# A change to a kernel

A Trainium2 kernel in raw Bass for eight cores. Each change is traced through the code before it is run; then its result is given, and at the end why.

## The inputs

From the reference program:

~~~python
D_MODEL = 1024
BATCH = 8
SEQ = 4096
DEPTH = 1
DEC_BATCH = 128
DEC_SEQ = 1
HEAD_DIM = 64
SWA_HEADS = 8
SWA_KV_HEADS = 2
SWA_GROUP = SWA_HEADS // SWA_KV_HEADS
WINDOW = 128
SWA_BLOCK = WINDOW
N_MEM = 256
MEM_HEADS = 4
RNN_WIDTH = 256
RNN_BLOCKS = 4
RNN_BLOCK_DIM = RNN_WIDTH // RNN_BLOCKS
CONV_WIDTH = 4
RG_C = 8.0
D_FF = 2816
EPS = 1e-6
NEG = -1e30
Q_SWA = SWA_HEADS * HEAD_DIM
KV_SWA = SWA_KV_HEADS * HEAD_DIM
Q_MEM = MEM_HEADS * HEAD_DIM
D_IN = Q_SWA + 2 * KV_SWA + Q_MEM + 2 * RNN_WIDTH
D_MIX = Q_SWA + Q_MEM + RNN_WIDTH
IN_SPLITS = (Q_SWA, Q_SWA + KV_SWA, Q_SWA + 2 * KV_SWA, Q_SWA + 2 * KV_SWA + Q_MEM,
             Q_SWA + 2 * KV_SWA + Q_MEM + RNN_WIDTH)
def setup_inputs(seed: int = 0) -> dict:
    key = jax.random.key(seed)
    ks = jax.random.split(key, 40)
    nrm = lambda k, shape, scale=1.0: scale * jax.random.normal(k, shape, jnp.float32)
    gain = lambda k: 1.0 + nrm(k, (DEPTH, D_MODEL), 0.02)
    a_init = jax.random.uniform(ks[30], (DEPTH, RNN_WIDTH), jnp.float32, 0.9, 0.999)
    sig = a_init ** (1.0 / RG_C)
    rg_lambda = jnp.log(sig) - jnp.log1p(-sig)
    return {
        'x_prompt': nrm(ks[0], (BATCH, SEQ, D_MODEL)),
        'x_sample': nrm(ks[1], (DEC_BATCH, DEC_SEQ, D_MODEL)),
        'mem_prompt': nrm(ks[2], (BATCH, N_MEM, D_MODEL)),
        'cache_swa_k': nrm(ks[3], (DEPTH, DEC_BATCH, WINDOW, SWA_KV_HEADS, HEAD_DIM)),
        'cache_swa_v': nrm(ks[4], (DEPTH, DEC_BATCH, WINDOW, SWA_KV_HEADS, HEAD_DIM)),
        'cache_mem_k': nrm(ks[5], (DEPTH, DEC_BATCH, N_MEM, MEM_HEADS, HEAD_DIM)),
        'cache_mem_v': nrm(ks[6], (DEPTH, DEC_BATCH, N_MEM, MEM_HEADS, HEAD_DIM)),
        'state_conv': nrm(ks[7], (DEPTH, DEC_BATCH, CONV_WIDTH - 1, RNN_WIDTH)),
        'state_rglru_h': nrm(ks[8], (DEPTH, DEC_BATCH, RNN_WIDTH), 0.5),
        'ln_ffn1_pre': gain(ks[9]),
        'ln_ffn1_post': gain(ks[10]),
        'w_ffn1_in': nrm(ks[11], (DEPTH, D_MODEL, 2 * D_FF), D_MODEL ** -0.5),
        'w_ffn1_out': nrm(ks[12], (DEPTH, D_FF, D_MODEL), D_FF ** -0.5),
        'ln_mix_pre': gain(ks[13]),
        'ln_mix_post': gain(ks[14]),
        'w_in': nrm(ks[15], (DEPTH, D_MODEL, D_IN), D_MODEL ** -0.5),
        'w_out': nrm(ks[16], (DEPTH, D_MIX, D_MODEL), D_MIX ** -0.5),
        'swa_sinks': nrm(ks[17], (DEPTH, SWA_HEADS), 0.5),
        'conv_w': nrm(ks[18], (DEPTH, CONV_WIDTH, RNN_WIDTH), CONV_WIDTH ** -0.5),
        'conv_b': nrm(ks[19], (DEPTH, RNN_WIDTH), 0.01),
        'rg_wa': nrm(ks[20], (DEPTH, RNN_BLOCKS, RNN_BLOCK_DIM, RNN_BLOCK_DIM), RNN_BLOCK_DIM ** -0.5),
        'rg_ba': nrm(ks[21], (DEPTH, RNN_BLOCKS, RNN_BLOCK_DIM), 0.01),
        'rg_wx': nrm(ks[22], (DEPTH, RNN_BLOCKS, RNN_BLOCK_DIM, RNN_BLOCK_DIM), RNN_BLOCK_DIM ** -0.5),
        'rg_bx': nrm(ks[23], (DEPTH, RNN_BLOCKS, RNN_BLOCK_DIM), 0.01),
        'rg_lambda': rg_lambda,
        'ln_mem': gain(ks[24]),
        'w_mem_kv': nrm(ks[25], (DEPTH, D_MODEL, 2 * Q_MEM), D_MODEL ** -0.5),
        'ln_ffn2_pre': gain(ks[26]),
        'ln_ffn2_post': gain(ks[27]),
        'w_ffn2_in': nrm(ks[28], (DEPTH, D_MODEL, 2 * D_FF), D_MODEL ** -0.5),
        'w_ffn2_out': nrm(ks[29], (DEPTH, D_FF, D_MODEL), D_FF ** -0.5),
    }
~~~

## The kernel

This version passes the check below. Parts that the changes do not touch are left out, as marked.

~~~python
import numpy as np
import concourse.bass as bass
import concourse.mybir as mybir
from concourse.bass_utils import run_bass_kernel_spmd
F32 = mybir.dt.float32
BF16 = mybir.dt.bfloat16
AF = mybir.ActivationFunctionType
ALU = mybir.AluOpType
AX = mybir.AxisListType
D = 1024
T = 4096
DFF = 2816
NFC = 22
NT = 512
NTILES = T // NT
EPS = 1e-6
NEG = -1e30
NCORES = 8
DB = 16
S = NTILES
RING = 15
EARLY = 6
class Sig:
    def __init__(self, nc, name, book):
        self.sem = nc.alloc_semaphore(name)
        self.at = book.setdefault(name, {})
        self.counting = book["counting"]
        self.n = 0
        self.held = {}
    def then_inc(self, ins, key, by=1):
        ins.then_inc(self.sem, by)
        self.n += by
        assert not self.counting or key not in self.at, key
        self.at[key] = self.n
    def wait_ge(self, eng, key):
        if self.counting and key not in self.at:
            return
        v = self.at[key]
        if self.held.get(id(eng), 0) < v:
            self.held[id(eng)] = v
            eng.wait_ge(self.sem, v)
class Banks:
    def __init__(self):
        self.freed = {}
    def claim(self, pe, b, *freed_by):
        for sig, event in self.freed.get(b, ()):
            sig.wait_ge(pe, event)
        self.freed[b] = freed_by
        return b
def emit(nc, book):
    def din(name, shape):
        return nc.dram_tensor(name, shape, F32, kind="ExternalInput").ap()
    def dout(name, shape):
        return nc.dram_tensor(name, shape, F32, kind="ExternalOutput").ap()
# ... lines 55 to 82 left out
    def sb(name, shape, dt=F32):
        return nc.alloc_sbuf_tensor(name, shape, dt)
# ... lines 85 to 89 left out
    xn = [sb("xn%d" % i, [128, D], BF16) for i in range(2)]
    xnT = [sb("xnT%d" % i, [128, 8, NT], BF16) for i in range(2)]
# ... lines 92 to 108 left out
    P = sb("P", [128, 4, 256], BF16)
    PT = sb("PT", [128, 1024], BF16)
# ... lines 111 to 148 left out
    ps = nc.alloc_psum_tensor("ps", [128, 7, 512], F32)
    psb = nc.alloc_psum_tensor("psb", [128, 1024], BF16)
    def sig(name):
        s = Sig(nc, name, book)
        sigs[name] = s
        return s
# ... lines 155 to 160 left out
    rgc_dve = sig("rgc_dve")
    xs_in = sig("xs_in")
    x_in = [[sig("x_in%d%d" % (a, s)) for s in range(4)] for a in range(2)]
    y_out = [[sig("y_out%d%d" % (a, s)) for s in range(4)] for a in range(2)]
    x_s_in = sig("x_s_in")
    y_s_out = sig("y_s_out")
    slab_in = [sig("slab_in%d" % i) for i in range(RING)]
    cast_in = [sig("cast_in%d" % i) for i in range(RING)]
    scr_out = [sig("scr_out%d" % i) for i in range(4)]
    scr_made = [sig("scr_made%d" % i) for i in range(4)]
    ss_done = sig("ss_done")
    var_done = sig("var_done")
    rstd_done = sig("rstd_done")
    xn_done = sig("xn_done")
    tr_mm = sig("tr_mm")
    xnT_done = sig("xnT_done")
    gate_mm = sig("gate_mm")
    up_mm = sig("up_mm")
    gate_done = sig("gate_done")
    th_done = sig("th_done")
    up_done = sig("up_done")
    out_mm = sig("out_mm")
    slab_used = sig("slab_used")
    ytmp_done = sig("ytmp_done")
    res_done = sig("res_done")
    proj_mm = sig("proj_mm")
    proj_act = sig("proj_act")
    proj_dve = sig("proj_dve")
    hist = sig("hist")
    qk_mm = sig("qk_mm")
    max_done = sig("max_done")
# ... lines 192 to 210 left out
    def f_points(fi, ti):
        return [("F", fi, ti, t) for t in range(31)]
    POINTS = f_points(0, 0) + [("MEM", 0, 0, 0)] + [("MP", 0, 0, g) for g in range(16)]
    for ti in range(NTILES):
# ... lines 215 to 222 left out
    POINT_NO = {p: n for n, p in enumerate(POINTS)}
    AT = {p: [] for p in POINTS}
    def weave(slots, ti, qk_at, after, rnn_at):
        for u in range(12):
            for ev, d in zip(("pv", "pt", "nz", "qk"), after):
                AT[slots[qk_at[u] + d]].append((ev, ti, u))
        for c in range(2):
            for ev, d in zip(("cv", "ub", "rr", "ri", "sq", "iu", "sc", "so"), rnn_at[c]):
                AT[slots[d]].append((ev, ti, c))
    DENSE = ([0, 2, 4, 6, 9, 11, 13, 15, 18, 20, 22, 24], (4, 3, 1, 0), ((1, 3, 5, 7, 8, 9, 10, 12), (12, 13, 14, 16, 17, 19, 20, 21)))
    LOOSE = ([5 * u for u in range(12)], (5, 4, 1, 0), ((8, 9, 11, 12, 13, 16, 18, 21), (33, 34, 36, 37, 38, 41, 43, 46)))
    for ti in range(2):
        weave(f_points(0, ti + 1), ti, *DENSE)
    for ti in range(2, NTILES - 1):
        weave(f_points(1, ti - 1) + f_points(0, ti + 1), ti, *LOOSE)
    weave(f_points(1, NTILES - 2), NTILES - 1, *DENSE)
    def norm(square, scale, transpose, *key):
        AT[square].append(("pre",) + key)
        AT[scale].append(("px",) + key)
        AT[transpose].append(("tr",) + key)
    for ti in range(NTILES):
        after = ("MO", 0, ti - 1, 0) if ti else ("MEM", 0, 0, 0)
# ... lines 245 to 256 left out
        else:
            norm(("MO", 0, ti - 1, 1), ("MO", 0, ti - 1, 2), ("MO", 0, ti - 1, 3), "mx", ti, 3)
        for s in range(4):
            AT["MO", 0, ti, s + 1].append(("post", "mx", ti, s))
        if ti < NTILES - 1:
            mp = [("MP", 0, ti + 1, g) for g in range(16)]
            norm(("MO", 0, ti, 3), ("MO", 0, ti, 4), mp[2], "f2", ti, 0)
            norm(("MO", 0, ti, 4), mp[0], mp[4], "f2", ti, 1)
            norm(mp[0], mp[1], mp[7], "f2", ti, 2)
            norm(mp[2], mp[3], mp[10], "f2", ti, 3)
        else:
            for s in range(4):
                k = ("MO", 0, ti, min(s + 2, 4))
                norm(k, k, ("F", 1, ti, 0), "f2", ti, s)
        if ti < NTILES - 2:
            for s in range(4):
                norm(*[("F", 1, ti, 5 * s + d) for d in (2, 3, 6)], "f1", ti + 2, s)
    for s in range(2):
        k = ("F", 0, 0, 22 + 2 * s)
        norm(k, k, ("F", 0, 0, 24 + 2 * s), "mem", 0, s)
    AT["MO", 0, 0, 1].append(("sktr", 0))
    AT["MO", 0, 0, 2].append(("sktr", 1))
    AT["MO", 0, 0, 4].append(("sqk", 0))
    for j, g in enumerate([0, 3, 6, 7, 9, 10, 11, 13]):
        AT["MP", 0, 1, g].append(("smtr", j))
    for q, g in enumerate([6, 9, 11, 14]):
        AT["MP", 0, 1, g].append(("smqk", q))
    AT["MP", 0, 1, 1].append(("scv", 0))
    AT["MP", 0, 1, 4].append(("srg", 0))
    AT["MP", 0, 1, 14].append(("spt", 0))
    def tanh_gate(fi, ti):
        return ti > 0 if fi == 0 else 0 < ti < NTILES - 1
    XBUF = {("f1", 0): 0, ("mx", 0): 1, ("mem", 0): 0, ("f1", 1): 0}
    b = 1
    for ti in range(NTILES):
        if ti < NTILES - 1:
            XBUF["mx", ti + 1] = b
            b = 1 - b
        XBUF["f2", ti] = b
        b = 1 - b
        if ti < NTILES - 2:
            XBUF["f1", ti + 2] = b
            b = 1 - b
    SEQ = []
    def f_pieces(fi):
        return [("i", fi, m, h) for m in range(NFC // 2) for h in range(2)] + [("o", fi, j, 0) for j in range(NFC // 2)]
    SEQ += [(0, p) for p in f_pieces(0)] + [(0, ("w", 0, h, 0)) for h in range(2)] + [(0, ("m", 0, c, 0)) for c in range(6)]
    for ti in range(NTILES):
        if ti < NTILES - 1:
            SEQ += [(ti + 1, p) for p in f_pieces(0)]
        SEQ += [(ti, ("z", 0, j, 0)) for j in range(4)]
        if ti < NTILES - 1:
            SEQ += [(ti + 1, ("m", 0, c, 0)) for c in range(6)]
        if ti == 0:
            SEQ += [(0, ("sk", 0, 0, 0))] + [(0, ("mk", 0, q, 0)) for q in range(4)] + [(0, ("sv", 0, 0, 0))] + [(0, ("mv", 0, q, 0)) for q in range(4)]
        SEQ += [(ti, p) for p in f_pieces(1)]
    SEQ_NO = {k: n for n, k in enumerate(SEQ)}
    BEHIND = [("i", 1, m, h) for m in range(NFC // 2) for h in range(2)]
    DIRECT = {}
    for n, (ti, p) in enumerate(SEQ):
        if p not in DIRECT and p not in BEHIND:
            DIRECT[p] = n
    TOUCH = sorted(DIRECT.values())
    STORED = [p for p in DIRECT if p[0] in "iomz"]
    STORED_NO = {p: j for j, p in enumerate(STORED)}
    BEHIND_NO = {p: j for j, p in enumerate(BEHIND)}
    scratch = {p: nc.dram_tensor("scr_" + "_".join(map(str, p)), [128, 2048], BF16).ap() for p in STORED + BEHIND}
    def source(p):
        kind, fi, m, h = p
        if kind == "i":
            return w_ffn_in[fi][m, h]
        if kind == "o":
            return w_ffn_out[fi][m]
        if kind in ("sk", "sv"):
            return cache_swa_k if kind == "sk" else cache_swa_v
        return {"w": w_mem_kv, "m": w_in, "z": w_out, "mk": cache_mem_k, "mv": cache_mem_v}[kind][m]
    def landed(eng, n):
        (cast_in if n in TOUCH else slab_in)[place[n]].wait_ge(eng, n)
    def in_scratch(eng, p):
        if p in BEHIND_NO:
            scr_made[BEHIND_NO[p] % 4].wait_ge(eng, p)
        else:
            scr_out[STORED_NO[p] % 4].wait_ge(eng, p)
# ... lines 340 to 349 left out
    def load_point(n):
        o = preceding.get(n)
        return min(-1 if o is None else release[o][0] + 1, first_use.get(n, 0))
    def wait_place(eng, n):
        o = preceding.get(n)
        if o is None:
            return
        _, name, event = release[o]
        sigs[name].wait_ge(eng, event)
        if o in TOUCH and SEQ[o][1] in STORED_NO:
            in_scratch(eng, SEQ[o][1])
    def slab(ti, p):
        t = ring[place[SEQ_NO[ti, p]]]
        if p[0] in "iw":
            return t.rearrange("p (k f) -> p k f", k=4)
        if p[0] in "oz":
            return t.rearrange("p (k f) -> p k f", k=2)
        if p[0] == "m":
            return t.rearrange("p (k f) -> p k f", k=8)
        if p[0] in ("sk", "sv"):
            return t.rearrange("p (b f) -> p b f", b=DB)
        return t.rearrange("p (b m f) -> p b m f", b=4, m=2)
    pre_nos = book.setdefault("pre_nos", {})
    post_nos = book.setdefault("post_nos", {})
    def pre_no(key):
        return pre_nos.setdefault(key, len(pre_nos))
    def post_no(key):
        return post_nos.setdefault(key, len(post_nos))
    def pre_before(key, d):
        no = pre_no(key) - d
        for k, v in pre_nos.items():
            if v == no:
                return k
        return None
    def small3(kind, no):
        k = (2 * no + kind) % 32 * 3
        return [small[:, k + i:k + i + 1] for i in range(3)]
    def rows(ti):
        return DB if ti == S else 128
    def x_at(ti, s):
        return x_s[:] if ti == S else x_res[:, ti % 2, s, :]
    def x_of(key):
        kind, ti, s = key
        if kind == "mem" or (kind == "f1" and 0 < ti < S):
            return xs[:]
        return x_at(ti, s)
    GAIN = {"f1": 0, "mx": 1, "f2": 2}
    PRE_GAIN = GAIN | {"mem": 3}
    def halves(t):
        return t.rearrange("p (a b) -> p a b", a=2)
    def unit(u):
        return ("swa", u // 3, u % 3) if u % 3 < 2 else ("mem", u // 3, 0)
    def unit_chunks(u):
        kind, s, j = unit(u)
        return slice(2 * j, 2 * j + 2) if kind == "swa" else slice(4, 6)
    def first_block(ti, u):
        return unit(u)[0] == "swa" and ti == 0 and unit(u)[1] == 0
    MP_GROUPS = [("k", 0)] + [("v", s) for s in range(4)] + [("q", c) for c in range(4)] + [("qm", c) for c in range(2)] + \
                [("x", c) for c in range(2)] + [("g", c) for c in range(2)]
    def mp_piece(what, c):
        if what == "q":
            return c // 2, (c % 2) * 128
        if what in ("k", "v"):
            return 2, 0 if what == "k" else 128
        return {"qm": 3, "x": 4, "g": 5}[what], c * 128
    def mo_bank(ti, s):
        return s % 3 * 2 if ti != S and ti > 0 else s % 2 * 2
    def mp_bank(ti, g):
        return (g + 2) % 6 if ti > 1 else g % 4
    MP_LAST = {0: ("q", 1), 1: ("q", 3), 2: ("v", 3), 3: ("qm", 1), 4: ("x", 1), 5: ("g", 1)}
    S_COL = {("k", 0): 0}
# ... lines 421 to 424 left out
        S_COL["x", c] = 112 + c * 16
        S_COL["g", c] = 144 + c * 16
    def pe_program(pe):
        banks = Banks()
        now = [0]
        def wait_slab(ti, p):
            n = SEQ_NO[ti, p]
            first_use.setdefault(n, now[0])
            landed(pe, n)
        def done_with(ti, p, by, event):
            release[SEQ_NO[ti, p]] = (now[0], {id(s): k for k, s in sigs.items()}[id(by)], event)
        def transposes(kind, ti, s):
            key = (kind, ti, s)
            pn = rows(ti)
            no = pre_no(key)
            banks.claim(pe, "psb", (xnT_done, key))
            xn_done.wait_ge(pe, key)
            for kc in range(8):
                m = pe.transpose(out=psb[:, kc * 128:kc * 128 + pn], in_=xn[no % 2][0:pn, kc * 128:(kc + 1) * 128], identity=ident[0:pn, 0:pn])
            tr_mm.then_inc(m, key)
        def qk(ti, u):
            kind, s, j = unit(u)
            for b in (4, 5):
                banks.claim(pe, b, (exp_done, (ti, u, 3)))
            tc = slice(s * 128, (s + 1) * 128)
            if kind == "swa":
                if u == 0:
                    for c in range(4):
                        proj_act.wait_ge(pe, (("q", c), ti))
                    proj_act.wait_ge(pe, (("k", 0), ti))
                    hist.wait_ge(pe, ("k", ti))
                k0 = s * 128 + (128 if first_block(ti, u) else 0)
                m0 = 128 if first_block(ti, u) else 0
                for kv in range(2):
                    pe.matmul(ps[:, 4 + kv, 0:512 - m0], lhsT=ident[:], rhs=mask[:].rearrange("p a b c -> p (a b c)")[:, m0:512], start=True, stop=False)
                for cl in range(2):
                    for kv in range(2):
                        pr = slice(kv * 64, (kv + 1) * 64)
                        m = pe.matmul(ps[:, 4 + kv, cl * 256:cl * 256 + s * 128 + 256 - k0], lhsT=mixT[pr, 2 * j + cl, tc], rhs=kT[pr, k0:s * 128 + 256],
                                      start=False, stop=cl == 1)
            else:
                if u == 2:
                    for c in range(2):
                        proj_act.wait_ge(pe, (("qm", c), ti))
                for cm in range(2):
                    for pm in range(2):
                        pr = slice(pm * 64, (pm + 1) * 64)
                        m = pe.matmul(ps[:, 4 + pm, cm * 256:(cm + 1) * 256], lhsT=mixT[pr, 4 + cm, tc], rhs=mkT[pr, cm, :], start=True, stop=True)
            qk_mm.then_inc(m, (ti, u))
        def p_transposes(ti, u):
            banks.claim(pe, "psb", (pt_done, (ti, u)))
            nz_done.wait_ge(pe, (ti, u))
            for blk in range(1 if first_block(ti, u) else 2):
                for h in range(4):
                    m = pe.transpose(out=psb[:, (blk * 4 + h) * 128:(blk * 4 + h + 1) * 128], in_=P[:, h, blk * 128:(blk + 1) * 128], identity=ident[:])
            pt_mm.then_inc(m, (ti, u))
        def pv(ti, u):
# ... lines 482 to 503 left out
        def gate(ti, c, gi):
            banks.claim(pe, 6, (rg_act, (ti, c, gi)))
            ub_done.wait_ge(pe, (ti, c))
            m = pe.matmul(ps[:, 6, :], lhsT=wbd[:, gi, c, :], rhs=rg_ub[:], start=True, stop=True)
            rg_mm.then_inc(m, (ti, c, gi))
        def s_key_transposes(i):
            p = ("sk", 0, 0, 0)
            wait_slab(0, p)
            banks.claim(pe, "psb", (s_act, ("kT", i)))
            for l in range(8):
                m = pe.transpose(out=psb[:, l * 128:(l + 1) * 128], in_=slab(0, p)[:, i * 8 + l, :], identity=ident[:])
            s_mm.then_inc(m, ("kT", i))
            if i == 1:
                done_with(0, p, s_mm, ("kT", 1))
        def s_qk():
            banks.claim(pe, 4, (s_act, "exp"))
            s_act.wait_ge(pe, ("kT", 1))
            s_pool.wait_ge(pe, "q_ex")
            proj_act.wait_ge(pe, (("k", 0), S))
            for bi in range(DB):
                pe.matmul(ps[:, 4, 0:128], lhsT=q_ex[:, bi, :], rhs=kT_all[:, bi, :], start=bi == 0, stop=bi == DB - 1)
            for bi in range(DB):
                m = pe.matmul(ps[:, 4, 128:129], lhsT=q_ex[:, bi, :], rhs=kT_s[:, bi:bi + 1], start=bi == 0, stop=bi == DB - 1)
            s_mm.then_inc(m, "qk")
        def s_mem_transposes(j):
            p = ("mk", 0, j // 2, 0)
            wait_slab(0, p)
            banks.claim(pe, "psb", (s_dve, ("mkT", j)))
            for l in range(2):
                for cm in range(2):
                    for mc in range(2):
                        k = l * 4 + cm * 2 + mc
                        m = pe.transpose(out=psb[:, k * 128:(k + 1) * 128], in_=slab(0, p)[:, (j % 2) * 2 + l, mc, cm * 128:(cm + 1) * 128], identity=ident[:])
            s_mm.then_inc(m, ("mkT", j))
            if j % 2:
                done_with(0, p, s_mm, ("mkT", j))
        def s_mem_qk(q):
            if q == 0:
                banks.claim(pe, 6, (s_act, "mexp"))
                s_pool.wait_ge(pe, "qm_ex")
            s_dve.wait_ge(pe, ("mkT", 2 * q + 1))
            t = mkT4[q % 2].rearrange("p (b c k) -> p b c k", b=4, c=2)
            for l in range(4):
                for cm in range(2):
                    bi = q * 4 + l
                    m = pe.matmul(ps[0:64, 6, 0:256], lhsT=qm_ex[:, cm, bi, :], rhs=t[:, l, cm, :], start=bi + cm == 0, stop=bi == DB - 1 and cm == 1)
            s_mm.then_inc(m, ("mqk", q))
        def s_p_transposes():
            banks.claim(pe, "psb", (s_act, "pT"))
            s_dve.wait_ge(pe, "p")
            m = pe.transpose(out=psb[:, 0:128], in_=p_s, identity=ident[:])
            s_mm.then_inc(m, "pT")
        def s_rest():
# ... lines 557 to 568 left out
            done_with(0, ("sv", 0, 0, 0), s_mm, "pv")
            banks.claim(pe, "psb", (s_act, "pmT"))
            s_dve.wait_ge(pe, "pm")
            for mc in range(2):
                m = pe.transpose(out=psb[:, mc * 64:(mc + 1) * 64], in_=pm_s[0:64, mc * 128:(mc + 1) * 128], identity=ident[0:64, 0:64])
            s_mm.then_inc(m, "pmT")
            s_act.wait_ge(pe, "pmT")
# ... lines 576 to 583 left out
                                      rhs=pmT_s[:, mc, bi * 4 + cm * 2:bi * 4 + cm * 2 + 2], start=mc == 0, stop=mc == 1)
                if bi % 4 == 3:
                    s_mm.then_inc(m, ("mpv", bi // 4))
                    done_with(0, p, s_mm, ("mpv", bi // 4))
        def s_gates():
            s_act.wait_ge(pe, "ub")
            s_act.wait_ge(pe, "exp")
            for gi in range(2):
                for c in range(2):
                    k = 256 + (gi * 2 + c) * DB
                    m = pe.matmul(ps[:, 4, k:k + DB], lhsT=wbd[:, gi, c, :], rhs=ub_s[:, c, :], start=True, stop=True)
            s_mm.then_inc(m, "gates")
        def events(p):
            now[0] = POINT_NO[p]
            for ev in AT[p]:
                if ev[0] == "tr":
                    transposes(*ev[1:])
                elif ev[0] == "qk":
                    qk(*ev[1:])
                elif ev[0] == "pt":
                    p_transposes(*ev[1:])
                elif ev[0] == "pv":
                    pv(*ev[1:])
                elif ev[0] in ("rr", "ri"):
                    gate(ev[1], ev[2], int(ev[0] == "ri"))
                elif ev[0] == "sktr":
                    s_key_transposes(ev[1])
                elif ev[0] == "sqk":
                    s_qk()
                elif ev[0] == "smtr":
                    s_mem_transposes(ev[1])
                elif ev[0] == "smqk":
                    s_mem_qk(ev[1])
                elif ev[0] == "spt":
                    s_p_transposes()
                elif ev[0] == "srg":
                    s_gates()
        def in_slot(fi, ti, fc):
            kind = "f1" if fi == 0 else "f2"
            if fc == 0:
                for s in range(4):
                    xnT_done.wait_ge(pe, (kind, ti, s))
                if ti == 0:
                    xnT_done.wait_ge(pe, (kind, S, 0))
            buf = xnT[XBUF[kind, ti]]
            key = (fi, ti, fc)
            for part in range(2):
# ... lines 631 to 641 left out
                else:
                    up_mm.then_inc(m, key)
            if ti == 0:
                for part in range(2):
# ... lines 646 to 720 left out
        def project(ti, g):
            what, c = MP_GROUPS[g]
            buf = xnT[XBUF["mx", ti]]
            if g == 0:
                for s in range(4):
                    xnT_done.wait_ge(pe, ("mx", ti, s))
                if ti == 0:
                    xnT_done.wait_ge(pe, ("mx", S, 0))
            pc, k = mp_piece(what, c)
            p = ("m", 0, pc, 0)
# ... lines 731 to 735 left out
            for kc in range(8):
# ... lines 737 to 739 left out
                else:
                    m = pe.matmul(ps[:, b, :], lhsT=w[:, kc, k:k + 128], rhs=buf[:, kc, :], start=kc == 0, stop=kc == 7)
            proj_mm.then_inc(m, ((what, c), ti))
            if ti == 0:
                if (what, c) in S_COL:
# ... lines 745 to 753 left out
                else:
                    return
                proj_mm.then_inc(m, ((what, c), S))
            if MP_LAST[pc] == (what, c):
                done_with(ti, p, proj_mm, ((what, c), S if ti == 0 else ti))
        def memory():
            for s in range(2):
                xnT_done.wait_ge(pe, ("mem", 0, s))
            buf = xnT[XBUF["mem", 0]]
            for s in range(2):
                b = banks.claim(pe, s, (proj_act, ("mem", s)))
                for kc in range(8):
                    p = ("w", 0, kc // 4, 0)
                    wait_slab(0, p)
                    m = pe.matmul(ps[:, b, :], lhsT=buf[:, kc, s * 128:(s + 1) * 128], rhs=slab(0, p)[:, kc % 4, :], start=kc == 0, stop=kc == 7)
                proj_mm.then_inc(m, ("mem", s))
            for cm in range(2):
                b = banks.claim(pe, 2 + cm, (proj_act, ("mem", 2 + cm)))
                for kc in range(8):
                    p = ("w", 0, kc // 4, 0)
                    m = pe.matmul(ps[:, b, 0:256], lhsT=slab(0, p)[:, kc % 4, cm * 128:(cm + 1) * 128], rhs=buf[:, kc, 0:256], start=kc == 0, stop=kc == 7)
                proj_mm.then_inc(m, ("mem", 2 + cm))
            for h in range(2):
                done_with(0, ("w", 0, h, 0), proj_mm, ("mem", 3))
# ... lines 778 to 782 left out
        for p in POINTS:
# ... lines 784 to 797 left out
            elif phase == "SM":
                s_rest()
                mix_out(S, 0)
                transposes("f2", S, 0)
    def act_program(act):
        squared = []
        def wait_junk():
            if squared:
                ss_done.wait_ge(act, squared[-1])
        def pre(kind, ti, s):
            key = (kind, ti, s)
            pn = rows(ti)
            no = pre_no(key)
            ss = small3(0, no)[0]
            if key == ("f1", S, 0):
                x_s_in.wait_ge(act, "in")
            elif kind == "f1" and ti == 0:
                x_in[0][s].wait_ge(act, 0)
            elif kind in ("f1", "mem"):
                xs_in.wait_ge(act, key)
            elif kind == "mx":
                res_done.wait_ge(act, ("f1", ti, s))
            else:
                res_done.wait_ge(act, ("mx", ti, s))
            wait_junk()
            a = act.activation(out=junk[0:pn], in_=x_of(key)[0:pn], func=AF.Square, scale=1.0 / 32, accum_out=ss[0:pn])
            ss_done.then_inc(a, ("pre",) + key)
            squared.append(("pre",) + key)
        def scaled(kind, ti, s):
            key = (kind, ti, s)
            pn = rows(ti)
            no = pre_no(key)
            r = small3(0, no)[2]
            rstd_done.wait_ge(act, ("pre",) + key)
            old = pre_before(key, 2)
            if old:
                tr_mm.wait_ge(act, old)
            a = act.activation(out=xn[no % 2][0:pn], in_=x_of(key)[0:pn], func=AF.Copy, scale=r[0:pn])
            xn_done.then_inc(a, key)
        def post(kind, ti, s):
            key = (kind, ti, s)
            pn = rows(ti)
            out_mm.wait_ge(act, key)
            b = mo_bank(ti, s) if kind == "mx" else 4 if ti == S else (s % 2) * 2
            ss = small3(1, post_no(key))[0]
            wait_junk()
            a = act.activation(out=halves(junk[0:pn]), in_=ps[0:pn, b:b + 2, :], func=AF.Square, scale=1.0 / (32 if kind == "mx" else 16),
                               accum_out=ss[0:pn])
            ss_done.then_inc(a, ("post",) + key)
            squared.append(("post",) + key)
        def exps(ti, u):
# ... lines 849 to 863 left out
        def take_p(ti, u):
            pt_mm.wait_ge(act, (ti, u))
            if (ti, u) != (0, 0):
                pv_mm.wait_ge(act, (ti, u - 1) if u else (ti - 1, 11))
            w = 512 if first_block(ti, u) else 1024
            a = act.activation(out=PT[:, 0:w], in_=psb[:, 0:w], func=AF.Copy)
            pt_done.then_inc(a, (ti, u))
        def conv_in(ti, c):
            u_step.wait_ge(act, (ti, c, 3))
            if (ti, c) != (0, 0):
                rg_mm.wait_ge(act, (ti, 0, 1) if c else (ti - 1, 1, 1))
            a = act.activation(out=rg_ub[:], in_=rg_u[:], func=AF.Copy)
            ub_done.then_inc(a, (ti, c))
        def decay(c, r, a_, note):
            a = act.activation(out=a_, in_=r, func=AF.Exp, scale=rgc[:, 4, c:c + 1], bias=rgc[:, 4, c:c + 1])
            note(a, "a")
            a = act.activation(out=r, in_=r, func=AF.Exp, scale=rgc[:, 5, c:c + 1], bias=rgc[:, 5, c:c + 1])
            note(a, "a2")
        def r_gate(ti, c):
            rg_mm.wait_ge(act, (ti, c, 0))
            if (ti, c) != (0, 0):
                rg_dve.wait_ge(act, ("scan", ti, 0) if c else ("scan", ti - 1, 1))
            a = act.activation(out=rg_r[:], in_=ps[:, 6, :], func=AF.Tanh, scale=0.5, bias=rgc[:, 1, c:c + 1])
            rg_act.then_inc(a, (ti, c, 0))
        def r_decay(ti, c):
            rg_act.wait_ge(act, (ti, c, 0))
            decay(c, rg_r[:], rg_a[:], lambda a, what: rg_act.then_inc(a, (ti, c, what)))
        def i_gate(ti, c):
            rg_mm.wait_ge(act, (ti, c, 1))
            a = act.activation(out=rg_i[:], in_=ps[:, 6, :], func=AF.Tanh, scale=0.5, bias=rgc[:, 2, c:c + 1])
            rg_act.then_inc(a, (ti, c, 1))
        def root(ti, c):
            rg_act.wait_ge(act, (ti, c, "a2"))
            a = act.activation(out=rg_r[:], in_=rg_r[:], func=AF.Sqrt, scale=-0.25, bias=cols[:, 3:4])
            rg_act.then_inc(a, (ti, c, "b"))
        def s_take_keys(i):
            s_mm.wait_ge(act, ("kT", i))
            a = act.activation(out=kT_all[:, i * 8:(i + 1) * 8, :], in_=psb[:].rearrange("p (b s) -> p b s", b=8), func=AF.Copy)
            s_act.then_inc(a, ("kT", i))
        def s_exps():
            s_dve.wait_ge(act, "max")
            a = act.activation(out=pf[:, 0:129], in_=ps[:, 4, 0:129], func=AF.Exp, bias=sm_s[:, 1:2], accum_out=sm_s[:, 2:3])
            s_act.then_inc(a, "exp")
            a = act.activation(out=sm_s[:, 3:4], in_=sink_col, func=AF.Exp, bias=sm_s[:, 1:2])
            s_act.then_inc(a, "exp_sink")
        def s_ub():
            s_dve.wait_ge(act, ("u", 1))
            a = act.activation(out=ub_s[:], in_=st_s[:, :, 5, :], func=AF.Copy)
            s_act.then_inc(a, "ub")
# ... lines 913 to 945 left out
        def s_pT():
            s_mm.wait_ge(act, "pT")
            a = act.activation(out=pT_s, in_=psb[:, 0:128], func=AF.Copy)
            s_act.then_inc(a, "pT")
        def norms(p):
            for ev in AT[p]:
                if ev[0] == "pre":
                    pre(*ev[1:])
                elif ev[0] == "px":
                    scaled(*ev[1:])
# ... lines 956 to 974 left out
        def after(p):
            for ev in AT[p]:
                if ev[0] == "rr":
                    r_decay(*ev[1:])
                elif ev[0] == "ub":
                    conv_in(*ev[1:])
                elif ev[0] == "sq":
                    root(*ev[1:])
            for ev in AT[p]:
                if ev[0] == "qk":
                    exps(*ev[1:])
# ... lines 986 to 1003 left out
        def take(ti, g):
            what, c = MP_GROUPS[g]
            if what in ("q", "qm", "k", "g"):
                proj_mm.wait_ge(act, ((what, c), ti))
                src = ps[:, mp_bank(ti, g), :]
                if what == "g":
# ... lines 1010 to 1015 left out
                else:
                    if ti:
                        out_mm.wait_ge(act, ("mx", ti - 1, 3))
                    a = act.activation(out=mixT[:, c if what == "q" else 4 + c, :], in_=src, func=AF.Copy, scale=0.125)
                proj_act.then_inc(a, ((what, c), ti))
            if ti == NTILES - 1 and (what, c) == ("v", 3):
                proj_mm.wait_ge(act, ((what, c), ti))
                a = act.activation(out=kvout[:], in_=ps[:, mp_bank(ti, g), 0:256], func=AF.Copy)
                proj_act.then_inc(a, ((what, c), ti))
            if ti == 0 and (what, c) == ("v", 3):
                proj_mm.wait_ge(act, ((what, c), S))
                a = act.activation(out=kvout[0:DB, :], in_=ps[0:DB, 5, 0:256], func=AF.Copy)
                proj_act.then_inc(a, ("kv", S))
            if ti == 0 and (what, c) == ("g", 1):
                proj_mm.wait_ge(act, ((what, c), S))
                a = act.activation(out=kT_s[:], in_=ps[:, 6, 0:16], func=AF.Copy)
                proj_act.then_inc(a, (("k", 0), S))
# ... lines 1033 to 1038 left out
        def memory():
            for s in range(2):
                proj_mm.wait_ge(act, ("mem", s))
                a = act.activation(out=th[s][:], in_=ps[:, s, :], func=AF.Copy)
                proj_act.then_inc(a, ("mem", s))
            for cm in range(2):
                proj_mm.wait_ge(act, ("mem", 2 + cm))
                a = act.activation(out=mkT[:, cm, :], in_=ps[:, 2 + cm, 0:256], func=AF.Copy)
                proj_act.then_inc(a, ("mem", 2 + cm))
            a = act.activation(out=rgc[:, 6, :], in_=rgc[:, 3, :], func=AF.Exp, scale=-1.0)
            rgc_act.then_inc(a, "exp")
# ... lines 1050 to 1062 left out
        for p in POINTS:
# ... lines 1064 to 1068 left out
            if phase == "F" and t == 30 and fi == 1 and ti == 0:
                post("f2", S, 0)
            elif phase == "MEM":
                memory()
            elif phase == "MP" and t < 15:
                take(ti, t)
            elif phase == "SM":
                s_rest()
                post("mx", S, 0)
                pre("f2", S, 0)
                scaled("f2", S, 0)
            after(p)
    def dve_program(dve):
        def take_xnT(kind, ti, s):
            key = (kind, ti, s)
            tr_mm.wait_ge(dve, key)
            pn = rows(ti)
            if ti == S:
                dst = xnT_s[:]
            else:
                dst = xnT[XBUF[kind, ti]][:, :, s * 128:(s + 1) * 128]
            gain = bass.AP(cst, PRE_GAIN[kind] * 8, [[65, 128], [1, 8], [0, pn]])
            i = dve.tensor_tensor(out=dst, in0=psb[:].rearrange("p (k c) -> p k c", k=8)[:, :, 0:pn], in1=gain, op=ALU.mult)
            xnT_done.then_inc(i, key)
        def post(kind, ti, s):
            key = (kind, ti, s)
            pn = rows(ti)
            r = small3(1, post_no(key))[2]
            b = mo_bank(ti, s) if kind == "mx" else 4 if ti == S else (s % 2) * 2
            out_mm.wait_ge(dve, key)
            ss_done.wait_ge(dve, ("post",) + key)
            for k, v in post_nos.items():
                if v == post_no(key) - 1:
                    res_done.wait_ge(dve, k)
            i = dve.tensor_tensor(out=halves(tmp[0:pn]), in0=ps[0:pn, b:b + 2, :], in1=halves(gpost[GAIN[kind]][0:pn]), op=ALU.mult)
            ytmp_done.then_inc(i, key)
            rstd_done.wait_ge(dve, ("post",) + key)
            ytmp_done.wait_ge(dve, key)
            if kind == "f1" and ti == S:
                x_s_in.wait_ge(dve, "in")
            elif kind == "f1":
                x_in[ti % 2][s].wait_ge(dve, ti)
            else:
                res_done.wait_ge(dve, ("f1" if kind == "mx" else "mx", ti, s))
            x = x_at(ti, s)[0:pn]
            i = dve.scalar_tensor_tensor(out=x, in0=tmp[0:pn], scalar=r[0:pn], in1=x, op0=ALU.mult, op1=ALU.add)
            res_done.then_inc(i, key)
        def maxima(ti, u):
# ... lines 1117 to 1150 left out
        def take_o(ti, u):
            kind, s, j = unit(u)
            pv_mm.wait_ge(dve, (ti, u))
            i = dve.tensor_copy(out=mixT[:, unit_chunks(u), s * 128:(s + 1) * 128], in_=ps[:, 6, 0:256].rearrange("p (c q) -> p c q", c=2))
            o_done.then_inc(i, (ti, u))
        def conv(u, taps, c, note, wait):
            i = dve.tensor_scalar(out=u, in0=taps[0], scalar1=convw[:, c, 0:1], scalar2=rgc[:, 0, c:c + 1], op0=ALU.mult, op1=ALU.add)
            note(i, 0)
            for j in range(1, 4):
                wait(j - 1)
                i = dve.scalar_tensor_tensor(out=u, in0=taps[j], scalar=convw[:, c, j:j + 1], in1=u, op0=ALU.mult, op1=ALU.add)
                note(i, j)
        def conv_in(ti, c):
            proj_dve.wait_ge(dve, (("x", c), ti))
            hist.wait_ge(dve, ("x", ti))
            if (ti, c) != (0, 0):
                rg_dve.wait_ge(dve, ("iu", ti, 0) if c else ("iu", ti - 1, 1))
                ub_done.wait_ge(dve, (ti, 0) if c else (ti - 1, 1))
            conv(rg_u[:], [xr[:, c, j:j + NT] for j in range(4)], c, lambda i, j: u_step.then_inc(i, (ti, c, j)),
                 lambda j: u_step.wait_ge(dve, (ti, c, j)))
        def gated(ti, c):
            rg_act.wait_ge(dve, (ti, c, 1))
            i = dve.scalar_tensor_tensor(out=rg_i[:], in0=rg_i[:], scalar=1.0, in1=rg_u[:], op0=ALU.add, op1=ALU.mult)
            rg_dve.then_inc(i, ("iu", ti, c))
# ... lines 1175 to 1187 left out
        def scan_out(ti, c):
            rg_dve.wait_ge(dve, ("scan", ti, c))
            proj_act.wait_ge(dve, (("g", c), ti))
            i = dve.tensor_tensor(out=mixT[:, 6 + c, :], in0=hbuf[:], in1=rg_g[:, c, :], op=ALU.mult)
            rg_dve.then_inc(i, ("o", ti, c))
            i = dve.tensor_copy(out=hlast[:, c:c + 1], in_=hbuf[:, NT - 1:NT])
            rg_dve.then_inc(i, ("h", ti, c))
        def s_take_mem(j):
            s_mm.wait_ge(dve, ("mkT", j))
            if j >= 4:
                s_mm.wait_ge(dve, ("mqk", j // 2 - 2))
            i = dve.tensor_copy(out=mkT4[(j // 2) % 2][:, (j % 2) * 1024:(j % 2 + 1) * 1024], in_=psb[:])
            s_dve.then_inc(i, ("mkT", j))
        def s_max():
            s_mm.wait_ge(dve, "qk")
            i = dve.tensor_reduce(out=sm_s[:, 0:1], in_=ps[:, 4, 0:129], axis=AX.X, op=ALU.max, negate=True)
            s_dve.then_inc(i, "max0")
            s_dve.wait_ge(dve, "max0")
            i = dve.tensor_tensor(out=sm_s[:, 1:2], in0=sm_s[:, 0:1], in1=cols[:, 5:6], op=ALU.min)
            s_dve.then_inc(i, "max")
        def s_conv():
            proj_act.wait_ge(dve, (("x", 1), S))
            s_in.wait_ge(dve, "state")
            for c in range(2):
                conv(st_s[:, c, 5, :], [st_s[:, c, k, :] for k in (0, 1, 2, 4)], c, lambda i, j: s_dve.then_inc(i, ("u", c) if j == 3 else ("u", c, j)),
                     lambda j: s_dve.wait_ge(dve, ("u", c, j)))
        def s_norm():
# ... lines 1215 to 1223 left out
            i = dve.tensor_scalar(out=sm_s[:, 9:10], in0=pf[:, 128:129], scalar1=sm_s[:, 5:6], scalar2=None, op0=ALU.mult)
            s_dve.then_inc(i, "pn")
            s_dve.wait_ge(dve, "pn")
            i = dve.tensor_scalar(out=d_s, in0=ident[:], scalar1=sm_s[:, 9:10], scalar2=None, op0=ALU.mult)
            s_dve.then_inc(i, "d")
# ... lines 1229 to 1258 left out
        def events(p):
            for ev in AT[p]:
                if ev[0] == "qk":
                    maxima(*ev[1:])
                elif ev[0] == "pv":
                    take_o(*ev[1:])
                elif ev[0] == "smtr":
                    s_take_mem(ev[1])
                elif ev[0] == "sqk":
                    s_max()
                elif ev[0] == "scv":
                    s_norm()
                    s_conv()
                elif ev[0] == "tr":
                    take_xnT(*ev[1:])
            for ev in AT[p]:
                if ev[0] == "post":
                    post(*ev[1:])
        def in_slot(fi, ti, fc):
# ... lines 1278 to 1280 left out
            if tanh_gate(fi, ti):
# ... lines 1282 to 1284 left out
                th_done.wait_ge(dve, key)
                up_mm.wait_ge(dve, key)
                i = dve.scalar_tensor_tensor(out=gT[:, fc, :], in0=t, scalar=0.5, in1=up, op0=ALU.mult, op1=ALU.mult)
            else:
                up_mm.wait_ge(dve, key)
                i = dve.tensor_tensor(out=gT[:, fc, :], in0=up, in1=gT[:, fc, :], op=ALU.mult)
            up_done.then_inc(i, key)
# ... lines 1292 to 1297 left out
        def take(ti, g):
            what, c = MP_GROUPS[g]
            if what == "x":
                proj_mm.wait_ge(dve, ((what, c), ti))
                hist.wait_ge(dve, ("x", ti))
                i = dve.tensor_copy(out=xr[:, c, 3:3 + NT], in_=ps[:, mp_bank(ti, g), :])
                proj_dve.then_inc(i, ((what, c), ti))
            elif what == "v":
                proj_mm.wait_ge(dve, ((what, c), ti))
                last = ti == NTILES - 1 and c == 3
                if last:
# ... lines 1309 to 1315 left out
        def memory():
            for s in range(2):
                proj_act.wait_ge(dve, ("mem", s))
                i = dve.tensor_copy(out=mv[:, s, :], in_=th[s][:, 256:512])
                proj_dve.then_inc(i, ("mv", s))
# ... lines 1321 to 1362 left out
    def pool_program(pool):
        touched = [0]
        behind = [0]
        def loads(upto):
            while touched[0] < len(TOUCH) and load_point(TOUCH[touched[0]]) <= upto:
                n = TOUCH[touched[0]]
                touched[0] += 1
                wait_place(pool, n)
                cast_in[place[n]].then_inc(pool.dma_start(out=ring[place[n]], in_=source(SEQ[n][1])), n, 16)
        def conversions(p):
            while behind[0] < len(BEHIND):
                j = behind[0]
                at = ("F", 0, 0, 24 + j) if j < EARLY else ("F", 0, 1, (j - EARLY) * 17 // 10)
                if POINT_NO[at] > POINT_NO[p]:
                    break
                behind[0] += 1
                if j >= 4:
                    scr_made[j % 4].wait_ge(pool, BEHIND[j - 4])
                scr_made[j % 4].then_inc(pool.dma_start(out=scratch[BEHIND[j]], in_=source(BEHIND[j])), BEHIND[j], 16)
        def rstd(key, s3, pn, eps):
            ss_done.wait_ge(pool, key)
            i = pool.tensor_tensor(out=s3[1][0:pn], in0=s3[0][0:pn], in1=eps[0:pn], op=ALU.add)
            var_done.then_inc(i, key)
            var_done.wait_ge(pool, key)
            i = pool.tensor_tensor(out=s3[2][0:pn], in0=s3[1][0:pn], in1=cols[0:pn, 0:1], op=ALU.pow)
            rstd_done.then_inc(i, key)
        def pre(kind, ti, s):
            rstd(("pre", kind, ti, s), small3(0, pre_no((kind, ti, s))), rows(ti), cols[:, 1:2])
        def post(kind, ti, s):
            rstd(("post", kind, ti, s), small3(1, post_no((kind, ti, s))), rows(ti), cols[:, 1:2] if kind == "mx" else cols[:, 2:3])
        def carry(ti):
            qk_mm.wait_ge(pool, (ti, 11))
            hist.then_inc(pool.tensor_copy(out=kT[:, 0:128], in_=kT[:, NT:NT + 128]), ("k", ti + 1))
            u_step.wait_ge(pool, (ti, 1, 3))
            hist.then_inc(pool.tensor_copy(out=xr[:, :, 0:3], in_=xr[:, :, NT:NT + 3]), ("x", ti + 1))
# ... lines 1398 to 1442 left out
        for p in POINTS:
# ... lines 1444 to 1457 left out
            elif phase == "F" and t == 30 and fi == 1 and ti == 0:
                post("f2", S, 0)
            elif phase == "SM":
                post("mx", S, 0)
                pre("f2", S, 0)
    def sp_program(sp):
        load_next = [0]
        stored = [0]
        def store(p):
            while stored[0] <= STORED_NO[p]:
                j = stored[0]
                stored[0] += 1
                q = STORED[j]
                n = DIRECT[q]
                landed(sp, n)
                if j >= 4:
                    scr_out[j % 4].wait_ge(sp, STORED[j - 4])
                scr_out[j % 4].then_inc(sp.dma_start(out=scratch[q], in_=ring[place[n]]), q, 16)
        def load(n):
            p = SEQ[n][1]
            o = preceding.get(n)
            if p in STORED_NO:
                store(p)
            if o in TOUCH and SEQ[o][1] in STORED_NO:
                store(SEQ[o][1])
            wait_place(sp, n)
            in_scratch(sp, p)
            slab_in[place[n]].then_inc(sp.dma_start(out=ring[place[n]], in_=scratch[p]), n, 16)
        def transfers(p):
            while stored[0] < len(STORED) and first_use.get(DIRECT[STORED[stored[0]]], 0) < POINT_NO[p]:
                store(STORED[stored[0]])
            while load_next[0] < len(SEQ):
                n = load_next[0]
                if n not in TOUCH:
                    if load_point(n) > POINT_NO[p]:
                        break
                    load(n)
                load_next[0] += 1
        def load_xs(kind, ti, s):
            key = (kind, ti, s)
            order = [k for k in pre_nos if k[0] == "mem" or (k[0] == "f1" and 0 < k[1] < S)]
            i = order.index(key) if key in order else 0
            if i:
                xn_done.wait_ge(sp, order[i - 1])
            src = mem_prompt[s * 128:(s + 1) * 128, :] if kind == "mem" else x_prompt[ti * NT + s * 128:ti * NT + (s + 1) * 128, :]
            xs_in.then_inc(sp.dma_start(out=xs[:], in_=src), key, 16)
        def load_x(ti, s):
            if ti > 1:
                y_out[ti % 2][s].wait_ge(sp, ti - 2)
            x_in[ti % 2][s].then_inc(sp.dma_start(out=x_res[:, ti % 2, s, :], in_=x_prompt[ti * NT + s * 128:ti * NT + (s + 1) * 128, :]), ti, 16)
        def store_y(ti, s):
            res_done.wait_ge(sp, ("f2", ti, s))
            y_out[ti % 2][s].then_inc(sp.dma_start(out=y_prompt[ti * NT + s * 128:ti * NT + (s + 1) * 128, :], in_=x_res[:, ti % 2, s, :]), ti, 16)
        XS_AT = {}
        for p in POINTS:
            for ev in AT[p]:
                if ev[0] == "pre" and (ev[1] == "mem" or ev[1] == "f1") and ev[2] != S:
                    XS_AT.setdefault(POINTS[max(0, POINT_NO[p] - 2)], []).append(ev[1:])
        for s in range(4):
            load_x(0, s)
        x_s_in.then_inc(sp.dma_start(out=x_s[:], in_=x_sample), "in", 16)
        for p in POINTS:
            phase, fi, ti, t = p
            transfers(p)
            for key in XS_AT.get(p, ()):
                load_xs(*key)
            if phase == "F" and fi == 1 and t in (26, 28, 30):
                store_y(ti, (t - 26) // 2)
            if phase == "F" and fi == 1 and t == 30:
                store_y(ti, 3)
            if phase == "MO" and ti == 3 and t == 0:
                small_out.then_inc(sp.dma_start(out=o_swa_k_s[0:127].rearrange("s b d -> s (b d)"), in_=cache_swa_k[1:128]), "k_shift", 16)
                small_out.then_inc(sp.dma_start(out=o_swa_v_s[0:127].rearrange("s b d -> s (b d)"), in_=cache_swa_v[1:128]), "v_shift", 16)
            if phase == "MP" and ti == 0 and t == 0:
                for s in range(2):
                    proj_act.wait_ge(sp, ("mem", s))
                    small_out.then_inc(sp.dma_start(out=o_mem_k_p[s * 128:(s + 1) * 128, :], in_=th[s][:, 0:256]), ("mk", s), 16)
                    small_out.then_inc(sp.dma_start(out=o_mem_v_p[s * 128:(s + 1) * 128, :], in_=th[s][:, 256:512]), ("mv", s), 16)
            if phase == "MP" and ti == 0 and t == 15:
                s_in.then_inc(sp.dma_start(out=st_s[:, :, 0:4, :], in_=states), "state", 16)
                proj_act.wait_ge(sp, ("kv", S))
                small_out.then_inc(sp.dma_start(out=o_swa_k_s[127], in_=kvout[0:DB, 0:128]), "k_new", 16)
                small_out.then_inc(sp.dma_start(out=o_swa_v_s[127], in_=kvout[0:DB, 128:256]), "v_new", 16)
                for r in range(8):
                    dst = bass.AP(vx_f, r * 128, [[8 * 128, DB], [1, 128]])
                    s_vx.then_inc(sp.dma_start(out=dst, in_=kvout[0:DB, 128:256]), "in" if r == 7 else r, 16)
                proj_act.wait_ge(sp, (("x", 1), S))
                small_out.then_inc(sp.dma_start(out=o_conv_s[:, :, 2, :], in_=st_s[:, :, 4, :]), "c_new", 16)
# ... lines 1546 to 1550 left out
            if phase == "F" and fi == 1 and ti == 0 and t == 30:
                res_done.wait_ge(sp, ("f2", S, 0))
                y_s_out.then_inc(sp.dma_start(out=y_sample, in_=x_s[:]), "out", 16)
                for c in range(2):
# ... lines 1555 to 1575 left out
def build():
    book = {"counting": True}
    emit(bass.Bass("TRN2", target_bir_lowering=False), book)
    book = {k: book[k] for k in ("release", "first_use", "pre_nos", "post_nos")} | {"counting": True}
    emit(bass.Bass("TRN2", target_bir_lowering=False), book)
    book["counting"] = False
    nc = bass.Bass("TRN2", target_bir_lowering=False)
    emit(nc, book)
    return nc
_NC_CACHE = {}
def _in_maps(inputs):
# ... lines 1587 to 1607 left out
    cst[:, 64] = np.tile(w["swa_sinks"], DB)
# ... lines 1609 to 1630 left out
def _gather(res):
    R = res.results
# ... lines 1633 to 1647 left out
def kernel(**inputs):
    if "nc" not in _NC_CACHE:
        _NC_CACHE["nc"] = build()
    nc = _NC_CACHE["nc"]
    res = run_bass_kernel_spmd(nc, _in_maps(inputs), core_ids=list(range(NCORES)))
    return _gather(res)
~~~

## The check

Each version is built for the chip and then run in the instruction-level simulator with its race detector on. The run must end, and the outputs must be finite and agree with the reference within bounds. A version can fail by a data race, a semaphore race, a deadlock, NaN or inf, wrong values, a read of memory that it has not written, or a refusal by the build. The simulator fills memory that was never written with NaN and refuses most reads of bytes that still belong to an earlier tile.

## Change 1, to the kernel above

~~~diff
--- before.py
+++ after.py
@@ -173,6 +173,7 @@
     rstd_done = sig("rstd_done")
     xn_done = sig("xn_done")
     tr_mm = sig("tr_mm")
+    tr_in = [sig("tr_in%d" % i) for i in range(2)]
     xnT_done = sig("xnT_done")
     gate_mm = sig("gate_mm")
     up_mm = sig("up_mm")
@@ -297,6 +298,15 @@
         if ti < NTILES - 2:
             XBUF["f1", ti + 2] = b
             b = 1 - b
+    def by_dma(kind, ti, s):
+        return ti != S and (kind == "f2" or (kind == "mx" and ti > 0) or (kind == "f1" and ti > 1))
+    def xnT_before(kind, ti):
+        uses = list(XBUF)
+        n = uses.index((kind, ti))
+        k, t = [u for u in uses[:n] if XBUF[u] == XBUF[kind, ti]][-1]
+        if k == "mem":
+            return proj_mm, ("mem", 3)
+        return (proj_mm, (("g", 1), t)) if k == "mx" else (up_mm, (0 if k == "f1" else 1, t, NFC - 1))
     SEQ = []
     def f_pieces(fi):
         return [("i", fi, m, h) for m in range(NFC // 2) for h in range(2)] + [("o", fi, j, 0) for j in range(NFC // 2)]
@@ -596,7 +606,7 @@
         def events(p):
             now[0] = POINT_NO[p]
             for ev in AT[p]:
-                if ev[0] == "tr":
+                if ev[0] == "tr" and not by_dma(*ev[1:]):
                     transposes(*ev[1:])
                 elif ev[0] == "qk":
                     qk(*ev[1:])
@@ -830,7 +840,9 @@
             r = small3(0, no)[2]
             rstd_done.wait_ge(act, ("pre",) + key)
             old = pre_before(key, 2)
-            if old:
+            if old and by_dma(*old):
+                tr_in[no % 2].wait_ge(act, old)
+            elif old:
                 tr_mm.wait_ge(act, old)
             a = act.activation(out=xn[no % 2][0:pn], in_=x_of(key)[0:pn], func=AF.Copy, scale=r[0:pn])
             xn_done.then_inc(a, key)
@@ -1081,14 +1093,18 @@
     def dve_program(dve):
         def take_xnT(kind, ti, s):
             key = (kind, ti, s)
-            tr_mm.wait_ge(dve, key)
             pn = rows(ti)
             if ti == S:
                 dst = xnT_s[:]
             else:
                 dst = xnT[XBUF[kind, ti]][:, :, s * 128:(s + 1) * 128]
             gain = bass.AP(cst, PRE_GAIN[kind] * 8, [[65, 128], [1, 8], [0, pn]])
-            i = dve.tensor_tensor(out=dst, in0=psb[:].rearrange("p (k c) -> p k c", k=8)[:, :, 0:pn], in1=gain, op=ALU.mult)
+            if by_dma(*key):
+                tr_in[pre_no(key) % 2].wait_ge(dve, key)
+                i = dve.tensor_tensor(out=dst, in0=dst, in1=gain, op=ALU.mult)
+            else:
+                tr_mm.wait_ge(dve, key)
+                i = dve.tensor_tensor(out=dst, in0=psb[:].rearrange("p (k c) -> p k c", k=8)[:, :, 0:pn], in1=gain, op=ALU.mult)
             xnT_done.then_inc(i, key)
         def post(kind, ti, s):
             key = (kind, ti, s)
@@ -1493,6 +1509,13 @@
                         break
                     load(n)
                 load_next[0] += 1
+        def transpose(kind, ti, s):
+            key = (kind, ti, s)
+            no = pre_no(key)
+            last, event = xnT_before(kind, ti)
+            last.wait_ge(sp, event)
+            xn_done.wait_ge(sp, key)
+            tr_in[no % 2].then_inc(sp.dma_start_transpose(out=xnT[XBUF[kind, ti]][:, :, s * 128:(s + 1) * 128], in_=xn[no % 2][:]), key, 16)
         def load_xs(kind, ti, s):
             key = (kind, ti, s)
             order = [k for k in pre_nos if k[0] == "mem" or (k[0] == "f1" and 0 < k[1] < S)]
@@ -1521,6 +1544,9 @@
             transfers(p)
             for key in XS_AT.get(p, ()):
                 load_xs(*key)
+            for ev in AT[p]:
+                if ev[0] == "px" and by_dma(*ev[1:]):
+                    transpose(*ev[1:])
             if phase == "F" and fi == 1 and t in (26, 28, 30):
                 store_y(ti, (t - 26) // 2)
             if phase == "F" and fi == 1 and t == 30:
~~~

### Trace

1. The hunks in order.
- Hunk 1 adds the signals `tr_in0` and `tr_in1`.
- Hunk 2 adds `by_dma` (f2 of every prompt tile, mx for tiles 1 to 7, f1 for tiles 2 to 7, never S) and `xnT_before`, which names the last matmul event of a buffer's earlier user.
- Hunk 3: the PE's `events` skips `transposes` for those keys.
- Hunk 4: ACT's `scaled` waits on `tr_in[no % 2]` when the key two numbers back went by DMA, else on `tr_mm`.
- Hunk 5: DVE's `take_xnT` multiplies `xnT` in place after `tr_in`, or reads `psb` after `tr_mm`.
- Hunk 6 adds SP's `transpose`, from `xn[no % 2]` into a 128-column slice of `xnT`.
- Hunk 7: SP calls it at each `px` point.

2. Operands of the new DMA. `xn` is bf16 `[128, 1024]`, and the destination is `xnT[...][:, :, s*128:(s+1)*128]`, bf16 `[128, 8, 128]` in SBUF. The Trainium skill's DMA page asks for HWDGE issue, an SBUF destination, 2-byte elements, a partition count that is a multiple of 16 and 32-byte alignment. SP is HWDGE, 128 is a multiple of 16, and the slice offset is s*256 bytes. All transposes come from SP alone, so there is one transposing stream. The skill does not say how a three-dimensional output is filled. The layout `take_xnT` expects is `[p, k, c]`, the natural one. No fault is visible here.

3. Is `xnT` free when the DMA writes it? The old writer, DVE, followed `tr_mm`, which came after the PE's earlier reads. The new writer waits `last.wait_ge(sp, event)`.
- `XBUF` by hand: f1 0→0, mx 0→1, mem→0, f1 1→0, mx 1→1, f2 0→0, f1 2→1, mx 2→0, f2 1→1, f1 3→0.
- For mx 1 the earlier user of buffer 1 is mx 0, event `(("g",1),0)`, the last projection group.
- For f2 0 it is f1 1, event `up_mm (0,1,21)`. For f1 2 it is mx 1. For mx 2 it is f2 0, event `up_mm (1,0,21)`.
- At the end, mx 7, f2 6 and f2 7 again alternate.

Each event is the last matmul over that buffer, and matmuls complete in program order. This closes.

4. Can two DMAs in flight share one `tr_in`? DMA number n waits `xn_done` of n, and `scaled` for n waits for the user of number n-2, of the same parity. If numbers follow time, one DMA per signal is in flight and a multiple of 16 means it landed. That rests on the numbering, taken up in step 6.

5. DVE in place: `tr_in[...].wait_ge(dve, key)` precedes the read of `dst`, and the PE waits `xnT_done`. Writer, modifier and reader are ordered. SP at a `px` point waits for ACT at that same point. Its `transfers(p)` has already loaded every slab whose first use is at or before p, because `load_point` is at most `first_use`. So SP's own queue closes no cycle.

6. Who assigns the numbers? `pre_no` is `pre_nos.setdefault(key, len(pre_nos))`: a key's number is the order of its first call, and `build` carries `pre_nos` into the later emissions. Before the change, the first caller in the PE was `no = pre_no(key)` in `transposes`, called for every key in time order. Hunk 3 removes that call for DMA keys. Does the order still follow time?

7. Numbering with the programs emitted in the order they are written, PE first. The calling lines are left out, so this order is inferred. The PE numbers only the non-DMA keys: f1 0 (4), f1 S (1), mem (2), f1 1 (4), mx 0 (4), mx S (1), f2 S (1). That is 17 keys, 0 to 16. The last is f2 S, at `transposes("f2", S, 0)` in phase "SM", so it takes 16. ACT then numbers DMA keys from 17 in `pre` order: the first mx 1 key is 17 and the second is 18.

8. Run `scaled` for number 18. `old = pre_before(key, 2)` finds number 16, f2 S. It is not by DMA, so the branch is `tr_mm.wait_ge(act, old)`. What is its value? `tr_mm` now counts one per PE transpose, and f2 S is the seventeenth, so the wait is for 17. Before SM only 16 have been made.

9. Does SM come after mx 1 on ACT? The tile-1 normalisations must precede `project(1, ...)`; the printed one for s=3 has its scale at `("MO", 0, 0, 2)`. `s_p_transposes` sits at `("MP", 0, 1, 14)`, and `SEQ` places `sv` and `mv`, which `s_rest` uses, after tile 1's "m" pieces. So SM follows MP of tile 1, and `scaled(mx, 1, ...)` runs earlier on ACT.

10. Closing the cycle. ACT waits for `tr_mm` 17. The PE's seventeenth transpose needs `xn_done.wait_ge(pe, ("f2", S, 0))`, which ACT produces at SM, later in its own in-order program. ACT cannot get there. SP then waits for `xn_done` of the same mx 1 key, DVE for `tr_in`, and the PE for `xnT_done`. Nothing moves. `held` does not help, since no earlier ACT wait on `tr_mm` reached 17.

11. Could another emission order avoid this?
- If SP were first, its new `pre_no(key)` would number the 28 mx, 32 f2 and 24 f1 DMA keys 0 to 83. The opening f1 key would then be 84 or later, and ACT would wait at the start for a late DMA: again a cycle.
- If ACT, DVE or Pool were first, all keys would be numbered in event order and this fault would vanish. Step 4 would then hold as well.

The written order, with the PE filling `release` and `first_use`, favours the PE first.

12. The counting pass does not expose the cycle. `assert not self.counting or key not in self.at` sees each key once, and a missing key is skipped by `wait_ge`. The final emission looks up `self.at[key]`, which exists. So the fault appears at run time.

13. Weighing. Operands, buffer reuse and semaphore sharing close. The numbering does not: removing the PE's call lets f2 S take number 16 ahead of the mx 1 keys, and ACT waits on its own later output. On that emission order it is certain on every schedule and stops the run at tile 1's mix normalisation. The forecast is a hang; the unseen order of the program calls is the remaining doubt.

Verdict before the run: it deadlocks (chance of passing: 23 in 100).

### Result

The version deadlocked.

~~~text
DeadlockException: Deadlock detected!
simulate(): machine quiescent with 5 timeline(s) still parked — deadlock:
  Core 0: ACT waits for PE, PE waits for PL, PL waits for ACT.
  Core 0: ACT is stuck at I-15730 (EventSemaphore, just before kernel.py:847): tr_mm (Sem167) is 16 and must be >= 17. PE I-2902 (Matmult, kernel.py:453) would add 1, but comes 504 instructions after I-2398, where PE is stuck.
  Core 0: PE is stuck at I-2398 (EventSemaphore, just before kernel.py:524): cast_in7 (Sem147) is 48 and must be >= 64. PL I-23336 (DMACopy, kernel.py:1387) would add 16, but comes 9 instructions after I-23327, where PL is stuck; 2 more instructions would add to it.
  Core 0: PL is stuck at I-23327 (EventSemaphore, just before kernel.py:1400): ss_done (Sem163) is 26 and must be >= 27. ACT I-15734 (Activation, kernel.py:833) would add 1, but comes 4 instructions after I-15730, where ACT is stuck; 173 more instructions would add to it.
  Core 0: DVE is stuck at I-19021 (EventSemaphore, just before kernel.py:1104): tr_in0 (Sem168) is 0 and must be >= 16. SP I-24326 (DmaTransposeAnt, kernel.py:1518) would add 16, but comes 1 instruction after I-24325, where SP is stuck; 41 more instructions would add to it.
  Core 0: SP is stuck at I-24325 (EventSemaphore, just before kernel.py:1518): xn_done (Sem166) is 17 and must be >= 18. ACT I-15731 (Activation, kernel.py:847) would add 1, but comes 1 instruction after I-15730, where ACT is stuck; 83 more instructions would add to it.
~~~

## Trying a fix

Steps 7 to 10 found it. `scaled` for number 18, the second mx 1 key, waits for `tr_mm` 17, the f2 S transpose (PE I-2902); `xn_done` stays at 17. Only the PE parks earlier than step 10 said, on `cast_in7`. The repair must number DMA keys in event order.

~~~diff
--- before.py
+++ after.py
@@ -607,6 +607,9 @@
             now[0] = POINT_NO[p]
             for ev in AT[p]:
-                if ev[0] == "tr" and not by_dma(*ev[1:]):
-                    transposes(*ev[1:])
+                if ev[0] == "tr":
+                    if by_dma(*ev[1:]):
+                        pre_no(ev[1:])
+                    else:
+                        transposes(*ev[1:])
                 elif ev[0] == "qk":
                     qk(*ev[1:])
~~~

The PE pass numbers every key at its `tr` point again, so f2 S follows the tile 1 mx keys and the f2 0 keys, and `old` is always an earlier key. One DMA per `tr_in` stays in flight. Remaining risks are the layout the transposing DMA writes and an ordering that left-out lines took from the removed `tr_mm` waits; both look smaller than the fault removed. Chance of passing: 77 in 100.

The patched version passed the check.

The run confirms the cure: numbering alone was changed, and the DMA transposes, their waits and the in-place multiply passed together. The patched version was not run on a chip. No order beyond the restored numbering is added, and nothing of the change is given up. The forecast's "numbers every key at its `tr` point" is false for f2 S, which the PE numbers through `transposes("f2", S, 0)` in phase "SM". That f2 S follows the f2 0 keys rests on left-out lines.

## Why change 1 failed

The rule comes from the code: a key's number is its place among first `pre_no` calls, and `scaled` waits for the reader of the key two numbers back. Before the change the PE's `no = pre_no(key)` ran for each key in its program order, which kept that key an earlier one. On a chip (not run) these in-order waits could not be met either: the Trainium skill's page on hangs lists unsatisfiable waits as a cause.

The trace in hindsight. The forecast was right, by the true cause. Steps 6 to 8 decided it.

False details:
- Step 5, "already loaded every slab": SP loads only `if n not in TOUCH`. Pool casts the others, including the one the PE awaits.
- Step 10, "the PE for `xnT_done`": the PE is parked on a cast slab, and Pool closes the cycle.
- Step 11, "If ACT, DVE or Pool were first, all keys would be numbered in event order": false for DVE, whose `take_xnT` calls `pre_no` only under `by_dma`.

The PE-first order in step 7 and the place of SM in step 9 were inferred from left-out lines. The message's numbers fit both, and the patched version, which restores only the PE's `pre_no` calls, could not have cured the hang unless those calls came before ACT's.

To carry over. When a change skips a call for some keys, check whether that call also assigned their order numbers on first use, and recompute which key each "two before" wait now names.
